# A change to a kernel

A Trainium2 kernel in Tile for eight cores. Each change is traced through the code before it is run; then its result is given, and at the end why.

## The inputs

From the reference program:

~~~python
D_MODEL = 1024
BATCH = 1
SEQ = 1024
DEPTH = 1
GRID_W = 64
CTX_LEN = 256
EPS = 1e-6
HY_WIDTH = D_MODEL // 2
HY_ORDER = 2
SHORT_CONV = 3
FILT_BANDS = 8
FILT_EMB = 1 + 2 * FILT_BANDS
FILT_HIDDEN = 64
DECAY_TARGET = 1e-2
FAST_DECAY_PCT = 0.3
SLOW_DECAY_PCT = 1.5
NA_HEADS = 8
NA_HEAD_DIM = 64
NA_WIDTH = NA_HEADS * NA_HEAD_DIM
NA_WIN_H = 8
NA_WIN_W = 16
NA_COL_BLOCK = 16
NA_COL_BAND = 32
N_EXPERTS = 16
EC_CAPACITY = 2
D_FF_EXPERT = 2816
COL_Q = 3 * HY_WIDTH
COL_K = COL_Q + NA_WIDTH
COL_V = COL_K + NA_WIDTH
COL_G_HY = COL_V + NA_WIDTH
COL_G_NA = COL_G_HY + D_MODEL
P_IN = COL_G_NA + D_MODEL
kernel_name = 'hybrid_hyena_natten_ec_dit_block'
~~~

The reference program's inputs, by name, type and shape, before any split over the cores:

~~~text
x: bfloat16 [1, 1024, 1024]
c: bfloat16 [1, 1024]
ctx: bfloat16 [1, 256, 1024]
c_ctx: bfloat16 [1024]
w_mod: bfloat16 [1, 1024, 6144]
b_mod: bfloat16 [1, 6144]
norm1_g: bfloat16 [1, 1024]
norm2_g: bfloat16 [1, 1024]
w_in: bfloat16 [1, 1024, 5120]
b_in: bfloat16 [1, 5120]
hy_short_w: bfloat16 [1, 3, 1536]
hy_short_b: bfloat16 [1, 1536]
hy_skip: bfloat16 [1, 2, 512]
filt_w1: bfloat16 [1, 17, 64]
filt_b1: bfloat16 [1, 64]
filt_w2: bfloat16 [1, 64, 64]
filt_b2: bfloat16 [1, 64]
filt_w3: bfloat16 [1, 64, 2048]
filt_freq: bfloat16 [1, 64]
na_rpb: bfloat16 [1, 8, 15, 31]
w_branch_hy: bfloat16 [1, 512, 1024]
w_branch_na: bfloat16 [1, 512, 1024]
w_out: bfloat16 [1, 1024, 1024]
w_router: bfloat16 [1, 1024, 16]
w_gate: bfloat16 [1, 16, 1024, 2816]
w_up: bfloat16 [1, 16, 1024, 2816]
w_down: bfloat16 [1, 16, 2816, 1024]
final_g: bfloat16 [1024]
~~~

## The kernel

This version passes the check below. Parts that the changes do not touch are left out, as marked.

~~~python
import math
from contextlib import ExitStack
import numpy as np
import ml_dtypes
import concourse.bass as bass
import concourse.tile as tile
from concourse import mybir
from concourse.kernels.custom_comms.mesh import (
    tile_mesh_allgather_device,
    tile_mesh_alltoall_device,
)
F32 = mybir.dt.float32
BF = mybir.dt.bfloat16
ACT = mybir.ActivationFunctionType
OP = mybir.AluOpType
AX = mybir.AxisListType
GROUPS = [list(range(8))]
L8 = ("core_a", "core_b", "hbm")
EPS = 1e-6
NEG = -1.0e30
def dbg(tc, name, ap):
    pass
def input_shard_spec():
    return {
        "w_mod": (None, None, L8),
        "b_mod": (None, L8),
        "hy_skip": (None, None, L8),
        "na_rpb": (None, L8, None, None),
        "w_gate": (None, L8, None, None),
        "w_up": (None, L8, None, None),
        "w_down": (None, L8, None, None),
    }
# ... lines 33 to 59 left out
def _ivm(s):
    return 16 + 2 * s + (2 if s > 3 else 0)
def _feats():
    L = 1024
    pos = np.arange(L, dtype=np.float64)
    t = pos / (L - 1)
    om = 2.0 * math.pi * pos / L
    bands = np.linspace(1e-4, 7, 8)
    ang = om[:, None] * bands[None]
    return np.concatenate([t[:, None], np.cos(ang), -np.sin(ang)], -1).T.astype(np.float32).copy()
def _deltas():
    mx = math.log(1e-2) / 0.3
    mn = math.log(1e-2) / 1.5
    d = -np.abs(np.linspace(mn, mx, 512)) / 1023.0
    return np.tile(d.reshape(8, 1, 64), (1, 128, 1)).astype(np.float32)
def _nat_consts():
    bf = ml_dtypes.bfloat16
    G = np.zeros((31, 127), np.float32)
# ... lines 78 to 90 left out
def kernel(tc, ins, outs):
# ... lines 92 to 105 left out
    iota_d = nc.inline_tensor(np.tile(np.arange(128), (128, 1)).astype(ml_dtypes.bfloat16), name="iota_tab")
# ... lines 107 to 114 left out
    def psum_phase(bufs):
        if "es" in ps_state:
            ps_state["es"].close()
        ps_state["es"] = ExitStack()
        ps_state["pool"] = ps_state["es"].enter_context(tc.psum_pool(name="psp", bufs=1))
        ps_state["bufs"] = bufs
    PS_WIDE = dict(mm=2, tp=2, na=1)
    PS_CONV = dict(mm=1, tp=1, na=2)
    cvp = es.enter_context(tc.psum_pool(name="cvp", bufs=1))
    psum_phase(PS_WIDE)
    def bank(tag, dt=F32):
        n = 2 if tag == "na" else 1
        pool, bufs = (cvp, 2) if tag == "cv" else (ps_state["pool"], ps_state["bufs"][tag])
        return pool.tile([128, (512 if dt == F32 else 1024) * n], dt, name=tag + "_ps", tag=tag, bufs=bufs)
    wg, wu, wd = ins["w_gate"], ins["w_up"], ins["w_down"]
    chunks, loads = {}, []
    FGS = [(4 * i, min(4, 22 - 4 * i)) for i in range(6)]
    order = []
    for e in range(2):
        for i in range(6):
            order += [(e, "g", i), (e, "u", i)]
        order += [(e, "d", i) for i in range(6)]
    wpools = {}
    SLOTS = ["A"] * 2 + ["B"] * 8 + ["C"] * 3
    SYNC = mybir.DependencyInfo(mybir.DependencyClass.Sync, mybir.DependencyReason.DATA)
    NOSYNC = mybir.DependencyInfo(mybir.DependencyClass.NoSync, mybir.DependencyReason.DATA)
    def load_next(after=()):
        i = len(loads)
        e, kind, fg = order[i]
        f0, nf = FGS[fg]
        t = wpools[SLOTS[i % 13]].tile([128, 4096], BF, name="wch", tag="wch")
        if kind == "d":
            v = t[:, 0 : 1024 * nf].rearrange("p (f n) -> p f n", f=nf)
            src = wd[0, e, 128 * f0 : 128 * (f0 + nf), :].rearrange("(f p) n -> p f n", p=128)
        else:
            v = t[:, 0 : 1024 * nf].rearrange("p (k n) -> p k n", k=8)
            src = (wg if kind == "g" else wu)[0, e, :, 128 * f0 : 128 * (f0 + nf)].rearrange("(k p) n -> p k n", p=128)
        ins_ = nc.sync.dma_start(out=v, in_=src)
        for a in after:
            tc.add_manual_dep(ins_.ins, a.ins.name, SYNC)
        loads.append(ins_)
        chunks[order[i]] = v
    id32 = keep.tile([128, 128], F32, name="id32")
    id16 = keep.tile([128, 128], BF, name="id16")
    cols = keep.tile([128, 51], F32, name="cols")
    modall = keep.tile([128, 8, 12], F32, name="modall")
    sc = keep.tile([128, 64], F32, name="sc")
    gT = keep.tile([128, 16, 128], F32, name="gT")
    wr = keep.tile([128, 8, 16], BF, name="wr")
    GWt = {}
    GWt["wrs"] = keep.tile([128, 8, 16], F32, name="wrs")
    GWt["lgB"] = keep.tile([128, 16], F32, name="lgB")
    triU = keep.tile([128, 128], F32, name="triU")
    io128 = keep.tile([128, 128], BF, name="io128")
    ones16 = keep.tile([128, 128], BF, name="ones16")
    mhalf = keep.tile([128, 1], F32, name="mhalf")
    zero16 = keep.tile([128, 128], BF, name="zero16")
    triB = keep.tile([128, 128], BF, name="triB")
# ... lines 173 to 180 left out
    xTo = T1.tile([128, 8, 128], BF, name="xTo")
    wloads = []
    N1, N2, FG, BG, BO, SW, SB = 0, 8, 16, 24, 40, 43, 49
    fbv = E2.tile([3, 2, 64], BF, name="fbv")
    for i, nm in enumerate(("filt_b1", "filt_b2", "filt_freq")):
        nc.gpsimd.dma_start(out=fbv[i : i + 1, 0, :], in_=ins[nm][:])
    nc.vector.tensor_copy(fbv[:, 1, :], fbv[:, 0, :])
    gt = pC.tile([31, 127], BF, name="gt")
    nc.gpsimd.dma_start(out=gt[:], in_=g_d[:])
    maskt = pC.tile([128, 64], BF, name="maskt")
    nc.gpsimd.dma_start(out=maskt[:], in_=mask_d[:])
    rpb = pC.tile([15, 31], BF, name="rpb")
    nc.gpsimd.dma_start(out=rpb[:], in_=ins["na_rpb"][0, 0])
    vecA = T1.tile([22, 128], BF, name="vecA")
    vecB = T1.tile([51, 128], BF, name="vecB")
    nc.gpsimd.memset(vecB[:], 0.0)
    rows = lambda t: t.rearrange("(k p) -> k p", p=128)
    drow = E2.tile([128, 64], F32, name="drow")
    nc.sync.dma_start(out=drow[:], in_=delt_d[bass.ds(pid, 1)].rearrange("a p o -> (a p) o"))
    tpos = E2.tile([128, 8], F32, name="tpos")
# ... lines 201 to 205 left out
    wmod = T1.tile([128, 8, 768], BF, name="wmod", tag="wm")
    nc.sync.dma_start(out=wmod[:], in_=ins["w_mod"][0].rearrange("(k p) n -> p k n", p=128))
    xt = T1.tile([128, 8, 1024], BF, name="xt", tag="t16")
# ... lines 209 to 213 left out
    featT = E2b.tile([17, 1024], F32, name="featT", tag="fe")
    fw1 = E2.tile([17, 64], BF, name="fw1")
    fw2 = E2.tile([128, 64], BF, name="fw2")
    fw3 = E2.tile([128, 4, 64], BF, name="fw3")
# ... lines 218 to 226 left out
    skrow = E2.tile([1, 128], BF, name="skrow")
# ... lines 228 to 248 left out
    wraw = T1a.tile([128, 8, 384], BF, name="wraw")
# ... lines 250 to 252 left out
    dfw = pC.tile([128, 16, 128], F32, name="dfw")
    nc.sync.dma_start(out=dfw[:], in_=dft_d[:, 0:16])
    ctxt = T1a.tile([128, 2, 1024], BF, name="ctxt", tag="ctxt")
# ... lines 256 to 263 left out
    with tc.high_priority():
        pv = bank("tp", BF)
        nc.tensor.transpose(pv[:, 0:22], vecA[:], id16[0:22, 0:22])
        colsA = T1.tile([128, 22], F32, name="colsA")
        nc.vector.tensor_copy(colsA[:], pv[:, 0:22])
        csig = T1.tile([128, 16], F32, name="csig")
        nc.scalar.activation(csig[:], colsA[:, 0:16], ACT.Tanh, scale=0.5)
        nc.vector.tensor_scalar(csig[:], csig[:], 0.5, 0.5, OP.mult, OP.add)
        nc.vector.tensor_mul(csig[:], csig[:], colsA[:, 0:16])
        csp = T1.tile([128, 8, 2, 2], BF, name="csp")
# ... lines 274 to 283 left out
        modown = T1.tile([128, 6, 2], F32, name="modown")
        modt = T1.tile([128, 6, 2, 2], F32, name="modt")
        nc.vector.tensor_copy(modt[:].rearrange("p a b c -> p (a b c)"), pm[:, 0:24])
        nc.vector.tensor_add(modown[:], modt[:, :, :, 0], modt[:, :, :, 1])
        mo_ = nc.vector.tensor_add(modown[:], modown[:], colsA[:, 16:22].unsqueeze(2).to_broadcast([128, 6, 2]))
    tile_mesh_allgather_device(
        tc, modall[:], modown[:].rearrange("p a b -> p (a b)"), "R p f -> S p R f", replica_groups=GROUPS
    )
    for ld in wloads:
        tc.add_manual_dep(ld.ins, mo_.ins.name, SYNC)
    mod = modall[:].rearrange("p r (a b) -> p (r a) b", b=2)
    def mcol(j, w=0):
        return mod[:, j, w : w + 1]
    dec = E2.tile([128, 8, 64], F32, name="dec")
    for b in range(8):
        nc.scalar.activation(dec[:, b], drow[:], ACT.Exp, scale=tpos[:, b : b + 1])
    fbc = E2.tile([128, 3], F32, name="fbc")
    pfb = bank("tp", BF)
    nc.tensor.transpose(pfb[:, 0:3], fbv[:].rearrange("a h n -> a (h n)"), id16[0:3, 0:3])
    nc.vector.tensor_copy(fbc[:], pfb[:, 0:3])
    fw1f = E2.tile([17, 64], F32, name="fw1f")
    nc.vector.tensor_copy(fw1f[:], fw1[:])
    fw2f = E2.tile([128, 64], F32, name="fw2f")
    nc.gpsimd.tensor_copy(fw2f[:], fw2[:])
    TWO_PI_HI = 6.28125
    TWO_PI_LO = 2 * math.pi - 6.28125
    MAGIC = 12582912.0
    def sin_layer(mms, bcol, name):
        h = E2.tile([128, 512], F32, name=name)
        ps = bank("mm")
        for g, (w, m) in enumerate(mms):
            nc.tensor.matmul(ps[64 * g : 64 * g + 64, :], w, m, start=True, stop=True)
        nc.vector.tensor_scalar(h[:], ps[:], fbc[:, bcol : bcol + 1], fbc[:, 2:3], OP.add, OP.mult)
        kk = E2.tile([128, 512], F32, name="kk", tag="kk")
# ... lines 318 to 326 left out
    xT = T1a.tile([128, 8, 1024], BF, name="xT")
    cT = T1a.tile([128, 8, 256], BF, name="cT")
    ssq = T1.tile([128, 10], F32, name="ssq")
    junk = T1.tile([128, 1024], BF, name="junk", tag="junk")
    def xsrc(b):
        return xt[:, b, :] if b < 8 else ctxt[:, b - 8, :]
    def xpose(b):
        ptt = bank("tp", BF)
        for k in range(8):
            nc.tensor.transpose(ptt[:, 128 * k : 128 * k + 128], xsrc(b)[:, 128 * k : 128 * k + 128], id16[:])
        dst = xT[:, :, 128 * b : 128 * b + 128] if b < 8 else cT[:, :, 128 * (b - 8) : 128 * (b - 8) + 128]
        (nc.vector.tensor_copy if b in (1, 4, 7) else nc.scalar.copy)(dst, ptt[:].rearrange("p (k t) -> p k t", k=8))
    def sumsq(b):
        nc.scalar.activation(junk[:], xsrc(b), ACT.Square, accum_out=ssq[:, b : b + 1])
    for b in range(8):
        xpose(b)
    h2h = E2.tile([128, 512], BF, name="h2h")
    h2l = E2.tile([128, 512], BF, name="h2l")
    nc.scalar.copy(h2h[:], h2f[:])
    nc.vector.tensor_sub(h2l[:], h2f[:], h2h[:])
    FU = E2.tile([128, 2, 8, 128], F32, name="FU")
    FUv = FU[:].rearrange("p a b (o n) -> p a b o n", o=2)
    for q in range(4):
        ps = bank("cv")
        for i in range(2):
            b = 2 * q + i
            g = 64 * (b // 4)
            for m, h_ in enumerate((h2h, h2l)):
                nc.tensor.matmul(
                    ps[:, 256 * i : 256 * i + 256], h_[g : g + 64, 128 * (b % 4) : 128 * (b % 4) + 128],
# ... lines 357 to 367 left out
    Fs = E2.tile([128, 8, 128], F32, name="Fs")
    fl3 = lambda t: t.rearrange("p b n -> p (b n)")
    nc.vector.tensor_add(Fs[:], FU[:, 0], FU[:, 1])
    nc.gpsimd.tensor_sub(FU[:, 0], FU[:, 0], FU[:, 1])
    pv = bank("na", BF)
    nc.tensor.transpose(pv[:, 0:51], vecB[:], id16[0:51, 0:51])
    nc.vector.tensor_copy(cols[:], pv[:, 0:51])
# ... lines 375 to 377 left out
    shp = T1.tile([128, 8, 2, 2], BF, name="shp")
    nc.vector.tensor_copy(shp[:, :, :, 0], mod[:, 0:8, :])
    nc.vector.tensor_sub(shp[:, :, :, 1], mod[:, 0:8, :], shp[:, :, :, 0])
    Whi = T1a.tile([128, 8, 384], BF, name="Whi")
    Wlo = T1a.tile([128, 8, 384], BF, name="Wlo")
    for k in range(8):
        nc.scalar.activation(Whi[:, k], wraw[:, k], ACT.Copy, scale=sc[:, k : k + 1])
        nc.vector.scalar_tensor_tensor(Wlo[:, k], wraw[:, k], sc[:, k : k + 1], Whi[:, k], OP.mult, OP.subtract)
    pz = bank("na")
    for g in range(3):
        for k in range(8):
# ... lines 389 to 392 left out
    zbt = T1.tile([128, 3, 2, 2], F32, name="zbt")
    nc.vector.tensor_copy(zbt[:].rearrange("p a b c -> p (a b c)"), pz[:, 0:12])
    zb = pC.tile([128, 3, 2], F32, name="zb")
    nc.vector.tensor_add(zb[:], zbt[:, :, :, 0], zbt[:, :, :, 1])
    nc.vector.tensor_add(zb[:], zb[:], cols[:, BO : BO + 3].unsqueeze(2).to_broadcast([128, 3, 2]))
    nzb = T1.tile([128, 3], F32, name="nzb")
    nc.vector.tensor_scalar(nzb[:], zb[:, :, 0], -1.0, None, OP.mult)
    swc = T1.tile([128, 2], F32, name="swc")
# ... lines 401 to 406 left out
    z3 = T1.tile([128, 3, 1026], F32, name="z3", tag="t16")
    zA, zB, zC = z3[:, 0], z3[:, 1], z3[:, 2]
    QQ = pC.tile([128, 1024], BF, name="QQ")
    KH = pC.tile([128, 1280], BF, name="KH")
    KL = pC.tile([128, 1280], BF, name="KL")
    vT_ = pC.tile([128, 1280], BF, name="vT_")
    uA = T1.tile([128, 1024], F32, name="uA", tag="wm")
    uB = T1.tile([64, 1024], F32, name="uB", tag="uB")
    vT = pC.tile([128, 8, 64], F32, name="vT")
    x1t = pC.tile([128, 8, 64], F32, name="x1t")
    x2t = pC.tile([128, 8, 64], F32, name="x2t")
    rr = T1.tile([128, 10], F32, name="rr")
    hbg = keep.tile([128, 16], F32, name="hbg")
    nc.vector.tensor_scalar(hbg[:], cols[:, BG : BG + 16], 0.5, None, OP.mult)
    rB = T1a.tile([128, 1280], F32, name="rB")
    def proj(g, hf, tag, ps=None):
        po = ps[:, 512 * hf : 512 * hf + 512] if ps is not None else None
        if ps is None:
            ps = bank(tag)
            po = ps[:]
        for i in range(16):
            k = i % 8
            w = (Whi if i < 8 else Wlo)[:, k, 128 * g : 128 * g + 128]
            nc.tensor.matmul(po, w, xT[:, k, 512 * hf : 512 * hf + 512], start=i == 0, stop=i == 15)
        return ps
    def zevac(ps, g, hf):
        o = 1 if g < 2 else 0
        sl = slice(o + 512 * hf, o + 512 * hf + 512)
        z = (zA, zB, zC)[g]
        nc.vector.tensor_mul(z[:, sl], ps, rB[:, 512 * hf : 512 * hf + 512])
    def shortconv(g, z, u, P):
        w0 = SW + 3 * g
        V = nc.vector
        V.tensor_copy(z[:, 0:1], nzb[:, g : g + 1])
        V.tensor_copy(z[:, 1025:1026], nzb[:, g : g + 1])
        nc.scalar.activation(
            u[:], z[0:P, 1:1025], ACT.Identity, bias=swc[0:P, g : g + 1], scale=cols[0:P, w0 + 1 : w0 + 2]
        )
        for d, o in ((0, 0), (2, 2)):
            w = cols[0:P, w0 + d : w0 + d + 1]
            V.scalar_tensor_tensor(u[:], z[0:P, o : o + 1024], w, u[:], OP.mult, OP.add)
    def row_stats(b0, b1, tag="na"):
        r_ = rr[:, b0:b1]
        nc.vector.tensor_scalar(r_, ssq[:, b0:b1], 1.0 / 1024, EPS, OP.mult, OP.add)
# ... lines 451 to 470 left out
        ps = bank("mm")
# ... lines 472 to 477 left out
    for hf in range(2):
        zevac(proj(2, hf, "tp")[:], 2, hf)
    for b in (8, 9):
        xpose(b)
        sumsq(b)
    row_stats(8, 10, "tp")
    Wc = T1a.tile([128, 8, 2, 128], BF, name="Wc", tag="ctxt")
    ct_ = T1.tile([128, 256], F32, name="ct_")
    wct = T1.tile([128, 8, 128], F32, name="wct", tag="hxf")
# ... lines 487 to 494 left out
    def stage1_even(U, A, B, A0, A8, tmp):
        V = nc.vector
# ... lines 497 to 512 left out
    def stage1_odd(U, A, B, tmp, t2):
        V = nc.vector
        p2, m2 = tmp[:, 2], tmp[:, 6]
        X = t2[:, 0:4]
# ... lines 517 to 522 left out
        E = t2[:, 8:16]
# ... lines 524 to 535 left out
    KR = pC.tile([128, 8, 2, 128], F32, name="KR")
    KW = pC.tile([128, 8, 128], F32, name="KW")
    ftmp = E2b.tile([128, 12, 128], F32, name="ftmp", tag="ftmp")
    ft2w = E2b.tile([128, 18, 128], F32, name="ft2", tag="ft2")
    ft2 = ft2w[:, 0:16]
    for part, U in ((0, Fs[:]), (1, FU[:, 0])):
        fe = E2b.tile([128, 2, 4, 128], F32, name="fe", tag="fe")
        fo = E2b.tile([128, 2, 4, 128], F32, name="fo", tag="fo")
# ... lines 544 to 576 left out
    zq = T1.tile([128, 1], F32, name="zq")
    kf = T1.tile([128, 1280], F32, name="kf", tag="wm")
# ... lines 579 to 590 left out
    div = E2b.tile([128, 18, 128], F32, name="div", tag="ft2")
# ... lines 592 to 594 left out
    qf = T1.tile([128, 1024], F32, name="qf", tag="uB")
    ql = T1.tile([128, 1024], BF, name="ql", tag="junk")
    bc8 = lambda t: t.unsqueeze(2).to_broadcast([128, 8, 128])
    G = nc.gpsimd
    hxf = T1.tile([128, 8, 128], F32, name="hxf", tag="hxf")
    def f_hxf():
        G.tensor_mul(hxf[:], xTo[:], rBo[:].unsqueeze(1).to_broadcast([128, 8, 128]))
        G.tensor_mul(hxf[:], hxf[:], bc8(sc[:, 0:8]))
        G.tensor_add(hxf[:], hxf[:], bc8(mod[:, 0:8, 0]))
    def f_hx():
        hxh = NAp.tile([128, 8, 128], BF, name="hxh")
        hxl = NAp.tile([128, 8, 128], BF, name="hxl")
        st["hx"] = (hxh, hxl)
        nc.scalar.copy(hxh[:], hxf[:])
        G.tensor_sub(hxl[:], hxf[:], hxh[:])
    def f_x2():
        shortconv(1, zB, uB, 64)
        ps = bank("mm")
        for b in range(8):
            nc.tensor.transpose(ps[:, 64 * b : 64 * b + 64], uB[:, 128 * b : 128 * b + 128], id32[0:64, 0:64])
        nc.scalar.copy(x2t[:], ps[:].rearrange("p (b n) -> p b n", b=8))
    def f_q():
        nc.scalar.activation(qf[hs], zB[hs, 1:1025], ACT.Identity, bias=zq[hs], scale=0.125)
        nc.scalar.copy(QQ[hs], qf[hs])
        nc.gpsimd.tensor_sub(ql[hs], qf[hs], QQ[hs])
        nc.sync.dma_start(out=QQ[lw], in_=ql[hs])
    def f_gate(q):
        def f():
# ... lines 623 to 633 left out
            for i in range(4):
                j = 4 * q + i
                nc.scalar.activation(
                    gT[:, j], ps[:, 128 * i : 128 * i + 128], ACT.Tanh, bias=hbg[:, j : j + 1], scale=0.5
                )
            nc.gpsimd.tensor_scalar(gT[:, 4 * q : 4 * q + 4], gT[:, 4 * q : 4 * q + 4], 0.5, 0.5, OP.mult, OP.add)
        return f
    def f_vtk():
        ps = bank("tp", BF)
        for b in range(10):
            nc.tensor.transpose(
                ps[:, 64 * b : 64 * b + 64], vT_[hs, 128 * b : 128 * b + 128], id16[hs, 64:128]
            )
        nc.vector.tensor_copy(vtk[:], ps[:, 0:512].rearrange("p (b n) -> p b n", b=8))
        nc.vector.tensor_copy(vck[:], ps[:, 512:640].rearrange("p (b n) -> p b n", b=2))
    def f_gw():
        T2c_s.close()
        E2b_s.close()
        T1_s.close()
        wpools["A"] = es.enter_context(tc.sbuf_pool(name="wA", bufs=2))
        GW = G_s.enter_context(tc.sbuf_pool(name="GW", bufs=1))
        for nm in ("RCh", "RCn"):
            GWt[nm] = GW.tile([128, 8, 128], BF, name=nm)
        for nm in ("WH", "WN", "WO"):
            GWt[nm] = GW.tile([128, 8, 1024], BF, name=nm)
        GWt["mf"] = GW.tile([128, 8, 128], F32, name="mf")
        GWt["mt"] = GW.tile([128, 4, 128], F32, name="mt")
        GWt["mh"] = GW.tile([128, 8, 128], BF, name="mh")
        GWt["ml"] = GW.tile([128, 8, 128], BF, name="ml")
        GWt["xo"] = GW.tile([128, 1024], BF, name="xo")
# ... lines 664 to 670 left out
    def hl_send(src, rc, tg):
        snd = NAp.tile([128, 8, 128], BF, name="snd_" + tg, tag="snd")
        hl = NAp.tile([128, 8, 2, 64], BF, name="hl_" + tg, tag="hl")
        nc.scalar.copy(hl[:, :, 0, :], src[:])
        nc.vector.tensor_sub(hl[:, :, 1, :], src[:], hl[:, :, 0, :])
        pt_ = bank("cv" if tg == "h" else "tp", BF)
        for b in range(8):
            nc.tensor.transpose(pt_[:, 128 * b : 128 * b + 128], hl[:, b].rearrange("p a n -> p (a n)"), id16[:])
        nc.vector.tensor_copy(snd[:], pt_[:].rearrange("p (b t) -> p b t", b=8))
        if tg == "h":
            f_gw()
        tile_mesh_alltoall_device(tc, GWt[rc][:], snd[:], replica_groups=GROUPS)
    def f_merge(W_, rc, q, tag):
        ps = bank(tag)
        for i in range(4):
            j = 4 * q + i
            for R in range(8):
                nc.tensor.matmul(
                    ps[:, 128 * i : 128 * i + 128], GWt[W_][:, R, 128 * j : 128 * j + 128],
                    GWt[rc][:, R], start=R == 0, stop=R == 7,
                )
        return ps[:].rearrange("p (i t) -> p i t", i=4)
    def f_ma(q):
        def f():
            sl = slice(4 * q, 4 * q + 4)
            nc.vector.tensor_mul(GWt["mf"][:, sl], f_merge("WH", "RCh", q, "cv"), gT[:, sl])
        return f
    G_s = ExitStack()
    st = {}
    def f_na_a(b):
        def f():
# ... lines 702 to 706 left out
            Tf = Tt[:].rearrange("p j k -> p (j k)")[:, 64 * j0 : 64 * j0 + nk]
            pss = bank("na")
            qs = slice(128 * b, 128 * b + 128)
            for lo_, hi_, k0 in ((0, 512, 64 * kr0), (512, nk, 64 * kr0 + 512), (nk, nk + 256, 1024)):
# ... lines 711 to 718 left out
            mx = NAp.tile([128, 1], F32, name="mx", tag="mx", bufs=2)
            nc.vector.reduce_max(mx[:], pss[:, 0 : nk + 256], AX.X, negate=True)
            Pm = NAp.tile([128, 832], BF, name="Pm", tag="Pm", bufs=2)
            sm = NAp.tile([128, 1], F32, name="sm", tag="sm", bufs=2)
# ... lines 723 to 725 left out
    def f_na_b(b):
        def f():
# ... lines 728 to 734 left out
            for i in range(2):
                segs.append((nk + 128 * i, 128, vck[:, i, :]))
            ptp = bank("tp", BF)
            for i, (s0, n, _) in enumerate(segs):
                nc.tensor.transpose(ptp[0:n, 128 * i : 128 * i + 128], Pm[:, s0 : s0 + n], id16[:])
            PT = NAp.tile([128, 7, 128], BF, name="PT", tag="PT", bufs=2)
            if interior:
# ... lines 742 to 747 left out
            po_ = bank("cv")[:, 0:64]
            for i, (s0, n, vv) in enumerate(segs):
                nc.tensor.matmul(po_, PT[0:n, i, :], vv, start=i == 0, stop=i == len(segs) - 1)
            nc.scalar.activation(nat[:, b, :], po_, ACT.Copy, scale=sm[:, 0:1])
        return f
    def long_conv(U, o, mulT, Y):
        V = nc.vector
        tmp = T2.tile([128, 12, 64], F32, name="ctmp", tag="ctmp")
        t2 = T2.tile([128, 16, 64], F32, name="ct2", tag="ct2")
        TR = [T2.tile([128, 4, 3, 64], F32, name="TR%d" % g, tag="TR%d" % g) for g in range(2)]
        YT = E2b.tile([128, 2, 4, 3, 64], F32, name="YT", tag="ftmp")
        YT = [YT[:, g] for g in range(2)]
        ZZ = E2b.tile([128, 2, 4, 2, 64], F32, name="ZZ", tag="fo")
        ZZ = [ZZ[:, g] for g in range(2)]
# ... lines 762 to 782 left out
        def pointwise(g, P):
            T = T2.tile([128, 2, 4, 2, 64], F32, name="pwt", tag="pwt")
            V.tensor_mul(T[:, 0], P, KR[:, 4 * g : 4 * g + 4, :, ko])
            V.tensor_mul(T[:, 1], P, KW[:, 4 * g : 4 * g + 4, ko].unsqueeze(2).to_broadcast([128, 4, 2, 64]))
            V.tensor_sub(YT[g][:, :, 0], T[:, 0, :, 0], T[:, 1, :, 1])
            V.tensor_add(YT[g][:, :, 1], T[:, 1, :, 0], T[:, 0, :, 1])
            V.tensor_scalar(YT[g][:, :, 2], YT[g][:, :, 0], -1.0, None, OP.mult)
# ... lines 790 to 816 left out
        cw = T2.tile([128, 16, 64], F32, name="cw", tag="ct2")
# ... lines 818 to 824 left out
        q8 = E2b.tile([128, 16, 64], F32, name="q8", tag="fe")
# ... lines 826 to 833 left out
        S_p = T2.tile([128, 2, 2, 64], F32, name="S_p", tag="S_p")
        S_m = T2.tile([128, 2, 2, 64], F32, name="S_m", tag="S_m")
# ... lines 836 to 868 left out
    y1 = T2.tile([128, 8, 64], F32, name="y1")
    y2 = T2.tile([128, 8, 64], F32, name="y2")
    for _ in long_conv(vT, 0, x1t, y1):
        pass
    pB = bank("na")
    for hf in range(2):
        proj(1, hf, None, pB)
        zevac(pB[:, 512 * hf : 512 * hf + 512], 1, hf)
    f_q()
    rpT = pC.tile([31, 16], BF, name="rpT")
    TB0 = pC.tile([128, 16, 64], BF, name="T0")
    TB1 = pC.tile([128, 16, 64], BF, name="T1")
    vtk = pC.tile([128, 8, 64], BF, name="vtk")
    vck = pC.tile([128, 2, 64], BF, name="vck")
    def f_tb():
        prp = bank("tp", BF)
        nc.tensor.transpose(prp[0:31, 0:15], rpb[:], id16[0:15, 0:15])
        nc.vector.memset(rpT[:], 0.0)
        nc.scalar.copy(rpT[:, 0:15], prp[0:31, 0:15])
        nc.gpsimd.memset(TB0[:], 0.0)
        for half in range(2):
            ps = bank("tp")
            nc.tensor.matmul(
                ps[0:64, :], id16[:, 0:64], maskt[:, 32 * half : 32 * half + 32].unsqueeze(2).to_broadcast([128, 32, 16]),
# ... lines 893 to 906 left out
    vrow = T1.tile([32, 128], F32, name="vrow")
    vcol = T1.tile([128, 4, 8], F32, name="vcol")
    for i, c_ in enumerate((mod[:, 16:24, 0], sc[:, 16:24], mod[:, 24:32, 0], mod[:, 40:48, 0])):
        nc.gpsimd.tensor_copy(vcol[:, i], c_)
    ps = bank("tp")
    nc.tensor.transpose(ps[0:32, 0:128], vcol[:].rearrange("p a b -> p (a b)"), id32[:])
    nc.scalar.copy(vrow[:], ps[0:32, 0:128])
    drp = es.enter_context(tc.tile_pool(name="drp", bufs=1, space=bass.MemoryType.DRAM))
    drow_ = drp.tile([4, 1024], F32, name="drow_")
    nc.gpsimd.dma_start(out=drow_[:].rearrange("v (k p) -> (v k) p", p=128), in_=vrow[:])
    for i, nm in enumerate(("g1B", "s2B", "shB")):
        GWt[nm] = rowsP.tile([128, 1024], F32, name=nm, tag=nm)
# ... lines 919 to 923 left out
    for _ in cv2:
        pass
    nc.vector.tensor_copy(xTo[:], xT[:, :, bass.ds(pid_v * 128, 128)])
    rBo = T1.tile([128, 128], F32, name="rBo")
# ... lines 928 to 933 left out
    nat = NAp.tile([128, 8, 64], F32, name="nat")
    wgt = NAp.tile([128, 8, 2048], BF, name="wgt")
    def ld_wgt(h):
        nc.sync.dma_start(
            out=wgt[:, :, 1024 * h : 1024 * h + 1024],
            in_=w_in[0, :, 3072 + 1024 * h : 4096 + 1024 * h].rearrange("(k p) n -> p k n", p=128),
        )
# ... lines 941 to 958 left out
    ps = bank("mm")
# ... lines 960 to 974 left out
    h2all = keepB.tile([128, 8, 1024], BF, name="h2all")
    x1k = keepB.tile([128, 1024], F32, name="x1k")
    wpools["B"] = es.enter_context(tc.sbuf_pool(name="wB", bufs=8, side="right"))
    for i in range(6):
        load_next([loads[-2]])
    mf, mt, mh, ml = (GWt[n] for n in ("mf", "mt", "mh", "ml"))
    T3_s = ExitStack()
    T3 = T3_s.enter_context(tc.sbuf_pool(name="T3", bufs=1))
    for q in range(2):
        sl = slice(4 * q, 4 * q + 4)
        nc.vector.tensor_mul(mt[:], f_merge("WN", "RCn", q, "mm"), gT[:, 8 + 4 * q : 12 + 4 * q])
        nc.vector.tensor_add(mf[:, sl], mf[:, sl], mt[:])
        last = nc.scalar.copy(mh[:, sl], mf[:, sl])
        nc.vector.tensor_sub(ml[:, sl], mf[:, sl], mh[:, sl])
    dbg(tc, "mf", mf)
    x1T = T3.tile([128, 8, 128], F32, name="x1T")
    lst = T3.tile([128, 4], F32, name="lst")
    plg = bank("na")
    h2tok = keepB.tile([128, 1024], BF, name="h2tok")
    h2f_ = GWt["mf"][:].rearrange("p a b -> p (a b)")
    junk = T3.tile([128, 512], F32, name="junk2")
    pso = [bank(t) for t in ("cv", "cv", "tp")]
    WOP = [(0, 512), (512, 256), (768, 256)]
    terms = [(m, t_, k) for q in range(2) for m, t_ in ((0, mh), (1, ml)) for k in range(4 * q, 4 * q + 4)]
    def wo_mm(i, part):
        c0, w = WOP[i]
        for m, t_, k in terms[8 * part : 8 * part + 8]:
            nc.tensor.matmul(
                pso[i][:, 0:w], t_[:, k], GWt["WO"][:, k, c0 : c0 + w],
                start=(m, k) == (0, 0), stop=(m, k) == (1, 7),
            )
    def wo_res(i):
        c0, w = WOP[i]
        hs_ = slice(c0, c0 + w)
        nc.vector.tensor_mul(x1k[:, hs_], pso[i][:, 0:w], GWt["g1B"][:, hs_])
        nc.vector.tensor_add(x1k[:, hs_], x1k[:, hs_], GWt["xo"][:, hs_])
        nc.scalar.activation(junk[:, 0:w], x1k[:, hs_], ACT.Square, accum_out=lst[:, i : i + 1])
        nc.gpsimd.tensor_mul(h2f_[:, hs_], x1k[:, hs_], GWt["s2B"][:, hs_])
    def wo_log(i):
        c0, w = WOP[i]
        n, k0 = w // 128, c0 // 128
        ps = bank("mm")
        for j in range(n):
            k = k0 + j
            nc.tensor.transpose(ps[:, 128 * j : 128 * j + 128], x1k[:, 128 * k : 128 * k + 128], id32[:])
        nc.vector.tensor_copy(x1T[:, k0 : k0 + n], ps[:, 0:w].rearrange("p (i t) -> p i t", i=n))
        for k in range(k0, k0 + n):
            nc.tensor.matmul(plg[:, 0:16], x1T[:, k], GWt["wrs"][:, k], start=k == 0, stop=k == 7)
    wo_mm(0, 0)
    wo_mm(0, 1)
    wo_res(0)
    wo_mm(1, 0)
    wo_mm(1, 1)
    wo_res(1)
    wo_mm(2, 0)
    wo_log(0)
    wo_mm(2, 1)
    wo_res(2)
    wo_log(1)
    wo_log(2)
    dbg(tc, "x1T", x1T)
    def rms_cols(ss, r):
        for i in range(1, ss.shape[1]):
            nc.vector.tensor_add(r, ss[:, 0:1] if i == 1 else r, ss[:, i : i + 1])
        nc.vector.tensor_scalar(r, r, 1.0 / 1024, EPS, OP.mult, OP.add)
        nc.gpsimd.tensor_tensor(r, r, mhalf[:], OP.pow)
    r2 = lst[:, 3:4]
    rms_cols(lst[:, 0:3], r2)
    affr = keep.tile([128, 8, 2], F32, name="affr")
    aff = T3.tile([128, 8, 2], F32, name="aff")
    affv = aff[:].rearrange("p a b -> p (a b)")
    lmx = T3.tile([128, 1], F32, name="lmx")
    lsm = T3.tile([128, 1], F32, name="lsm")
    nc.vector.scalar_tensor_tensor(affv, plg[:, 0:16], r2, GWt["lgB"][:], OP.mult, OP.add)
    nc.vector.reduce_max(lmx[:], affv, AX.X, negate=True)
    nc.scalar.activation(affv, affv, ACT.Exp, bias=lmx[:, 0:1], accum_out=lsm[:])
    nc.vector.reciprocal(lsm[:], lsm[:])
    fin = nc.vector.tensor_scalar(affv, affv, lsm[:, 0:1], None, OP.mult)
    dbg(tc, "aff", aff)
    tile_mesh_alltoall_device(tc, affr[:], aff[:], replica_groups=GROUPS)
    h2i = nc.vector.scalar_tensor_tensor(h2tok[:], h2f_, r2, GWt["shB"][:], OP.mult, OP.add)
    tc.add_manual_dep(h2i.ins, fin.ins.name, NOSYNC)
    tile_mesh_allgather_device(tc, h2all[:], h2tok[:], "R p f -> S p R f", replica_groups=GROUPS)
    T3_s.close()
    G_s.close()
    wpools["C"] = es.enter_context(tc.sbuf_pool(name="wC", bufs=3))
    post = es.enter_context(tc.sbuf_pool(name="post", bufs=1))
    aB = post.tile([128, 2, 1024], F32, name="aB", tag="p8")
    def bcast(e):
        ps = bank("na") if e else None
        for q in range(2):
            pq = ps[:, 512 * q : 512 * q + 512] if e else bank("mm")[:]
            for i in range(4):
                t_ = nc.tensor.transpose(
                    pq[:, 128 * i : 128 * i + 128], affr[:, 4 * q + i, e : e + 1].to_broadcast([128, 128]), id32[:]
                )
            nc.scalar.copy(aB[:, e, 512 * q : 512 * q + 512], pq)
        return t_
    with tc.high_priority():
        got_aff = bcast(0)
    for i in range(len(order) - len(loads)):
        load_next([got_aff] if i < 1 else [loads[-2]])
    affh = post.tile([128, 8, 2, 2], BF, name="affh")
    ST = post.tile([128, 2, 1024], BF, name="ST")
    g2B = rowsP.tile([128, 1024], F32, name="g2B", tag="g1B")
    fgB = rowsP.tile([128, 1024], BF, name="fgB", tag="s2B")
    nc.gpsimd.dma_start(out=g2B[:], in_=drow_[3:4, :].to_broadcast([128, 1024]))
    nc.gpsimd.dma_start(out=fgB[:], in_=ins["final_g"][:].unsqueeze(0).to_broadcast([128, 1024]))
    gsl = post.tile([128, 2], F32, name="gsl")
    xeT = [post.tile([128, 8, 128], BF, name="xe%d" % e) for e in range(2)]
    SSt = [post.tile([128, 8, 128], BF, name="SS%d" % e, tag="SS%d" % e) for e in range(2)]
    def rank(e):
        cnt = bank("cv")
        te = post.tile([128, 8, 128], BF, name="te", tag="te")
        for b in range(8):
            nc.gpsimd.tensor_scalar(te[:, b], aB[:, e, 128 * b : 128 * b + 128], affr[:, b, e : e + 1], None, OP.is_equal)
        nc.gpsimd.tensor_mul(te[:], te[:], triB[:].unsqueeze(1).to_broadcast([128, 8, 128]))
        nc.tensor.matmul(cnt[:, 0:8], zero16[:], ones16[:, 0:8], start=True, stop=False)
        for b in range(8):
            s_ = affr[:, b, e : e + 1]
            cm = post.tile([128, 1024], BF, name="cm", tag="cm", bufs=3)
            n = 128 * b + 128
            nc.vector.tensor_scalar(cm[:, 0:n], aB[:, e, 0:n], s_, None, OP.is_lt)
            if b < 7:
                nc.vector.tensor_scalar(cm[:, n:1024], aB[:, e, n:], s_, None, OP.is_le)
            for c in range(8):
                nc.tensor.matmul(cnt[:, c : c + 1], cm[:, 128 * c : 128 * c + 128], ones16[:, 0:1], start=False, stop=False)
        for b in range(8):
            nc.tensor.matmul(cnt[:, b : b + 1], te[:, b], ones16[:, 0:1], start=False, stop=b == 7)
        rk = post.tile([128, 8], F32, name="rk", tag="rk", bufs=2)
        nc.vector.tensor_copy(rk[:], cnt[:, 0:8])
        for b in range(8):
            nc.vector.tensor_scalar(SSt[e][:, b], io128[:], rk[:, b : b + 1], None, OP.is_equal)
    def slots(e):
        ps = bank("tp", BF)
        for b in range(8):
            nc.tensor.transpose(ps[:, 128 * b : 128 * b + 128], SSt[e][:, b], id16[:])
        nc.vector.tensor_copy(ST[:, e], ps[:])
    def gather(e):
        SS = SSt[e]
        for q in range(2):
            ps = bank("mm")
            for i in range(4):
                k = 4 * q + i
                for b in range(8):
                    nc.tensor.matmul(
                        ps[:, 128 * i : 128 * i + 128], h2all[:, b, 128 * k : 128 * k + 128], SS[:, b],
                        start=b == 0, stop=b == 7,
                    )
            nc.scalar.copy(xeT[e][:, 4 * q : 4 * q + 4], ps[:].rearrange("p (i n) -> p i n", i=4))
        pg = bank("tp")
        for b in range(8):
            nc.tensor.matmul(pg[:, 0:2], SS[:, b], affh[:, b, e], start=b == 0, stop=b == 7)
        gs2 = post.tile([128, 2], F32, name="gs2", tag="gs2")
        nc.vector.tensor_copy(gs2[:], pg[:, 0:2])
        nc.vector.tensor_add(gsl[:, e : e + 1], gs2[:, 0:1], gs2[:, 1:2])
    nc.vector.tensor_copy(affh[:, :, :, 0], affr[:])
    nc.vector.tensor_sub(affh[:, :, :, 1], affr[:], affh[:, :, :, 0])
    with tc.high_priority():
        rank(0)
        gather(0)
    bcast(1)
    rank(1)
    slots(0)
    dbg(tc, "ST", ST)
    hT = [post.tile([128, 22, 128], BF, name="hT", tag="hT") for e in range(2)]
    yS = rowsP.tile([128, 2, 1024], BF, name="yS", tag="shB")
    def gate_up(e, i):
        f0, nf = FGS[i]
        pgt, put = bank("mm"), bank("cv")
        for kind, ps in (("g", pgt), ("u", put)):
            w = chunks[(e, kind, i)]
            for f in range(nf):
                for k in range(8):
                    nc.tensor.matmul(
                        ps[:, 128 * f : 128 * f + 128], w[:, k, 128 * f : 128 * f + 128], xeT[e][:, k],
                        start=k == 0, stop=k == 7,
                    )
        gsb = post.tile([128, 512], F32, name="gsb", tag="gsb", bufs=2)
        nc.scalar.activation(gsb[:, 0 : 128 * nf], pgt[:, 0 : 128 * nf], ACT.Silu)
        nc.vector.tensor_mul(
            hT[e][:, f0 : f0 + nf].rearrange("p f t -> p (f t)"), gsb[:, 0 : 128 * nf], put[:, 0 : 128 * nf]
        )
    def down(e, i, dhs, pd):
        f0, nf = FGS[i]
        w = chunks[(e, "d", i)]
        for f in range(nf):
            for dh in dhs:
                nc.tensor.matmul(
                    pd[:, 512 * dh : 512 * dh + 512], hT[e][:, f0 + f], w[:, f, 512 * dh : 512 * dh + 512],
                    start=f0 + f == 0, stop=f0 + f == 21,
                )
    def yscale(e, dh, pd):
        hs_ = slice(512 * dh, 512 * dh + 512)
        nc.vector.scalar_tensor_tensor(yS[:, e, hs_], pd[:, hs_], gsl[:, e : e + 1], g2B[:, hs_], OP.mult, OP.mult)
    for i in range(6):
        gate_up(0, i)
    gather(1)
    slots(1)
    pd0 = bank("na")
    for i in range(6):
        down(0, i, (0, 1), pd0)
    for dh in range(2):
        yscale(0, dh, pd0)
    for i in range(6):
        gate_up(1, i)
    pd1 = bank("na")
    h2v = h2all[:].rearrange("p a b -> p (a b)")
    COL = [(0, 512), (512, 256), (768, 256)]
    PT2 = [h2v[:, 8 * c0 : 8 * (c0 + w)].rearrange("p (s n) -> p s n", s=8) for c0, w in COL]
    RC2 = [
        post.tile([128, 8, w], BF, name="RC2_%d" % i, **({"tag": "p8"} if i == 0 else {}))
        for i, (c0, w) in enumerate(COL)
    ]
    lst2 = post.tile([128, 4], F32, name="lst2")
    xf = rowsP.tile([128, 1024], F32, name="xf", tag="g1B")
    jk2 = post.tile([128, 512], F32, name="jk2", tag="gsb", bufs=2)
    ztok = post.tile([128, 1024], BF, name="ztok")
    zw = [wpools["C"].tile([128, 4096], BF, name="zw", tag="wch") for _ in range(2)]
    zv = [zw[0][:], zw[1][:, 0:2048], zw[1][:, 2048:4096]]
    zall = [v.rearrange("p (r n) -> p r n", r=8) for v in zv]
    rall = post.tile([128, 8, 1], F32, name="rall")
    ov = out[0].rearrange("(r p) d -> p r d", p=128)
    def down_cols(i, fis):
        c0, w = COL[i]
        for fi in fis:
            f0, nf = FGS[fi]
            for f in range(nf):
                nc.tensor.matmul(
                    pd1[:, c0 : c0 + w], hT[1][:, f0 + f], chunks[(1, "d", fi)][:, f, c0 : c0 + w],
                    start=f0 + f == 0, stop=f0 + f == 21,
                )
        if 5 not in fis:
            return
        cs = slice(c0, c0 + w)
        nc.vector.scalar_tensor_tensor(yS[:, 1, cs], pd1[:, cs], gsl[:, 1:2], g2B[:, cs], OP.mult, OP.mult)
    def combine(i):
        c0, w = COL[i]
        n = 512 // w
        for g in range(0, 8, n):
            ps = bank(("mm", "cv")[g // n % 2])
            for j in range(n):
                for e in range(2):
                    nc.tensor.matmul(
                        ps[:, w * j : w * j + w], ST[:, e, 128 * (g + j) : 128 * (g + j) + 128],
                        yS[:, e, c0 : c0 + w], start=e == 0, stop=e == 1,
                    )
            (nc.scalar.copy if g // n % 2 else nc.vector.tensor_copy)(
                PT2[i][:, g : g + n], ps[:].rearrange("p (j n) -> p j n", j=n)
            )
        tile_mesh_alltoall_device(tc, RC2[i][:], PT2[i], replica_groups=GROUPS)
    def own_sum(i):
        c0, w = COL[i]
        cs = slice(c0, c0 + w)
        ps = bank("tp")
        for R in range(8):
            nc.tensor.matmul(ps[:, 0:w], id16[:], RC2[i][:, R], start=R == 0, stop=R == 7)
        nc.vector.tensor_add(xf[:, cs], ps[:, 0:w], x1k[:, cs])
        nc.scalar.activation(jk2[:, 0:w], xf[:, cs], ACT.Square, accum_out=lst2[:, i : i + 1])
        nc.vector.tensor_mul(ztok[:, cs], xf[:, cs], fgB[:, cs])
        tile_mesh_allgather_device(tc, zall[i], ztok[:, cs], "R p f -> S p R f", replica_groups=GROUPS)
    down_cols(0, range(4))
    down_cols(1, range(4))
    down_cols(0, (4, 5))
    down_cols(1, (4, 5))
    combine(0)
    down_cols(2, range(6))
    combine(1)
    combine(2)
    for i in range(3):
        own_sum(i)
    r3 = lst2[:, 3:4]
    rms_cols(lst2[:, 0:3], r3)
    tile_mesh_allgather_device(tc, rall[:], r3, "R p f -> S p R f", replica_groups=GROUPS)
    for r in range(8):
        for i, (c0, w) in enumerate(COL):
            dst = h2all[:, r, c0 : c0 + w]
            if r % 3 == 2:
                nc.scalar.activation(dst, zall[i][:, r], ACT.Copy, scale=rall[:, r])
            else:
                nc.vector.tensor_scalar(dst, zall[i][:, r], rall[:, r], None, OP.mult)
        nc.sync.dma_start(out=ov[:, r], in_=h2all[:, r])
    ps_state["es"].close()
    es.close()
~~~

## The check

Each version is built for the chip and then run in the instruction-level simulator with its race detector on. The run must end, and the outputs must be finite and agree with the reference within bounds. A version can fail by a data race, a semaphore race, a deadlock, NaN or inf, wrong values, a read of memory that it has not written, or a refusal by the build. The simulator fills memory that was never written with NaN and refuses most reads of bytes that still belong to an earlier tile. Tile gives a tile its slot at its first write; tiles of one tag take their slots in the order in which the code first writes them, while other ready work may be reordered; a deadlock over slots is found when the kernel is built.

## Change 1, to the kernel above

~~~diff
--- before.py
+++ after.py
@@ -1178,7 +1178,6 @@
         yscale(0, dh, pd0)
     for i in range(6):
         gate_up(1, i)
-    pd1 = bank("na")
     h2v = h2all[:].rearrange("p a b -> p (a b)")
     COL = [(0, 512), (512, 256), (768, 256)]
     PT2 = [h2v[:, 8 * c0 : 8 * (c0 + w)].rearrange("p (s n) -> p s n", s=8) for c0, w in COL]
@@ -1189,11 +1188,12 @@
     lst2 = post.tile([128, 4], F32, name="lst2")
     xf = rowsP.tile([128, 1024], F32, name="xf", tag="g1B")
     jk2 = post.tile([128, 512], F32, name="jk2", tag="gsb", bufs=2)
-    ztok = post.tile([128, 1024], BF, name="ztok")
-    zw = [wpools["C"].tile([128, 4096], BF, name="zw", tag="wch") for _ in range(2)]
-    zv = [zw[0][:], zw[1][:, 0:2048], zw[1][:, 2048:4096]]
-    zall = [v.rearrange("p (r n) -> p r n", r=8) for v in zv]
-    rall = post.tile([128, 8, 1], F32, name="rall")
+    ztok = post.tile([128, 512], BF, name="ztok")
+    ztok1 = post.tile([128, 514], BF, name="ztok1")
+    zw = wpools["C"].tile([128, 4096], BF, name="zw", tag="wch")
+    zall0 = zw[:].rearrange("p (r n) -> p r n", r=8)
+    zall1 = post.tile([128, 8, 514], BF, name="zall1")
+    pdt = [bank("tp")[:], bank("tp")[:, 0:256], bank("na")[:, 0:256]]
     ov = out[0].rearrange("(r p) d -> p r d", p=128)
     def down_cols(i, fis):
         c0, w = COL[i]
@@ -1201,17 +1201,17 @@
             f0, nf = FGS[fi]
             for f in range(nf):
                 nc.tensor.matmul(
-                    pd1[:, c0 : c0 + w], hT[1][:, f0 + f], chunks[(1, "d", fi)][:, f, c0 : c0 + w],
+                    pdt[i], hT[1][:, f0 + f], chunks[(1, "d", fi)][:, f, c0 : c0 + w],
                     start=f0 + f == 0, stop=f0 + f == 21,
                 )
         if 5 not in fis:
             return
         cs = slice(c0, c0 + w)
-        nc.vector.scalar_tensor_tensor(yS[:, 1, cs], pd1[:, cs], gsl[:, 1:2], g2B[:, cs], OP.mult, OP.mult)
-    def combine(i):
+        nc.vector.scalar_tensor_tensor(yS[:, 1, cs], pdt[i], gsl[:, 1:2], g2B[:, cs], OP.mult, OP.mult)
+    def combine(i, s0=0, s1=8):
         c0, w = COL[i]
         n = 512 // w
-        for g in range(0, 8, n):
+        for g in range(s0, s1, n):
             ps = bank(("mm", "cv")[g // n % 2])
             for j in range(n):
                 for e in range(2):
@@ -1222,17 +1222,18 @@
             (nc.scalar.copy if g // n % 2 else nc.vector.tensor_copy)(
                 PT2[i][:, g : g + n], ps[:].rearrange("p (j n) -> p j n", j=n)
             )
-        tile_mesh_alltoall_device(tc, RC2[i][:], PT2[i], replica_groups=GROUPS)
+        if s1 == 8:
+            tile_mesh_alltoall_device(tc, RC2[i][:], PT2[i], replica_groups=GROUPS)
     def own_sum(i):
         c0, w = COL[i]
         cs = slice(c0, c0 + w)
-        ps = bank("tp")
+        ps = bank("na")
         for R in range(8):
             nc.tensor.matmul(ps[:, 0:w], id16[:], RC2[i][:, R], start=R == 0, stop=R == 7)
         nc.vector.tensor_add(xf[:, cs], ps[:, 0:w], x1k[:, cs])
         nc.scalar.activation(jk2[:, 0:w], xf[:, cs], ACT.Square, accum_out=lst2[:, i : i + 1])
-        nc.vector.tensor_mul(ztok[:, cs], xf[:, cs], fgB[:, cs])
-        tile_mesh_allgather_device(tc, zall[i], ztok[:, cs], "R p f -> S p R f", replica_groups=GROUPS)
+        z = ztok1[:, c0 - 512 : c0 - 512 + w] if i else ztok[:]
+        nc.vector.tensor_mul(z, xf[:, cs], fgB[:, cs])
     down_cols(0, range(4))
     down_cols(1, range(4))
     down_cols(0, (4, 5))
@@ -1240,19 +1241,27 @@
     combine(0)
     down_cols(2, range(6))
     combine(1)
-    combine(2)
-    for i in range(3):
-        own_sum(i)
+    combine(2, 0, 4)
+    own_sum(0)
+    combine(2, 4, 8)
+    tile_mesh_allgather_device(tc, zall0, ztok[:], "R p f -> S p R f", replica_groups=GROUPS)
+    own_sum(1)
+    own_sum(2)
     r3 = lst2[:, 3:4]
     rms_cols(lst2[:, 0:3], r3)
-    tile_mesh_allgather_device(tc, rall[:], r3, "R p f -> S p R f", replica_groups=GROUPS)
+    nc.vector.tensor_copy(ztok1[:, 512:513], r3)
+    nc.vector.tensor_sub(ztok1[:, 513:514], r3, ztok1[:, 512:513])
+    tile_mesh_allgather_device(tc, zall1[:], ztok1[:], "R p f -> S p R f", replica_groups=GROUPS)
+    rall = post.tile([128, 8], F32, name="rall")
+    nc.vector.tensor_add(rall[:], zall1[:, :, 512], zall1[:, :, 513])
     for r in range(8):
-        for i, (c0, w) in enumerate(COL):
-            dst = h2all[:, r, c0 : c0 + w]
+        r3 = rall[:, r : r + 1]
+        for c0, z in ((0, zall0), (512, zall1)):
+            dst = h2all[:, r, c0 : c0 + 512]
             if r % 3 == 2:
-                nc.scalar.activation(dst, zall[i][:, r], ACT.Copy, scale=rall[:, r])
+                nc.scalar.activation(dst, z[:, r, 0:512], ACT.Copy, scale=r3)
             else:
-                nc.vector.tensor_scalar(dst, zall[i][:, r], rall[:, r], None, OP.mult)
+                nc.vector.tensor_scalar(dst, z[:, r, 0:512], r3, None, OP.mult)
         nc.sync.dma_start(out=ov[:, r], in_=h2all[:, r])
     ps_state["es"].close()
     es.close()
~~~

### Trace

**Step 1. The diff, hunk by hunk.**
- Hunk 1 removes `pd1 = bank("na")`, a two-bank PSUM tile.
- Hunk 2 narrows `ztok` to 512 columns and adds `ztok1` [128, 514]. It takes one `zw` from `wC` in place of two, adds `zall1` [128, 8, 514] in `post`, and adds `pdt` (two "tp" tiles, one "na" tile).
- Hunk 3 points the matmuls and the `yS` evacuation at `pdt[i]`, and gives `combine` a range `s0`, `s1`.
- Hunk 4 triggers the all-to-all only when `s1 == 8`. `own_sum` moves to "na", writes `ztok` or `ztok1`, and no longer gathers.
- Hunk 5 splits `combine(2)` around `own_sum(0)` and gathers twice in place of four times. The statistic travels as two BF16 columns, is rebuilt in `rall` [128, 8], and the final scaling is rewritten.

**Step 2. Do the new PSUM tiles get slots?** The first trips are `down_cols(0, range(4))` and `down_cols(1, range(4))`. `pdt[0]` is first written with `start=True` at fi=0, f=0. `pdt[1]` is first written before `pdt[0]` is read, because that read comes only in `down_cols(0, (4, 5))`. In traced order two "tp" tiles are therefore live at once.

`PS_WIDE` gives tp=2, and `PS_CONV` gives tp=1. Under the second, the write of `pdt[1]` would wait for the release of `pdt[0]`, which is only traced behind it. The switch back after the convolution phase is not printed, so the active setting cannot be read directly. The printed tail never holds two "tp" tiles at once by necessity, so it does not decide this either. The constants do fit the hardware in both settings: 2+2+2 plus 2 for "cv" is 8 banks, and 1+1+4+2 is 8. The matter stays open, with no printed line that shows a failure.

**Step 3. Do the "na" tiles cross?** `pd0` is read by `yscale(0, dh, pd0)` before `pdt[2]` is first written in `down_cols(2, range(6))`. `pdt[2]` is read by the `yS` instruction at the end of that call. The `ps = bank("na")` of `own_sum(0)` is first written later. With one slot the sequence is pd0, pdt[2], own_sum 0, 1, 2, each released by a read that needs nothing later. It closes on the `if 5 not in fis: return` line, since fis=range(6) reaches the read.

**Step 4. Accumulation bits.** The Trainium skill's PSUM page says a first matmul clears the bits over the whole bank for the quadrants written. Groups 0 and 1 are interleaved: 0 with fi 0..3, 1 with fi 0..3, 0 with 4 and 5, 1 with 4 and 5. They are separate tiles, and PSUM tiles are padded to a bank, so the start of group 1 cannot clear group 0. The last matmul has f0+f = 20+1 = 21, giving `stop`. The widths 512, 256, 256 match `c0 : c0 + w`. No bits are lost.

**Step 5. `combine` in two halves.** For i=2, w=256 and n=2. The first half runs g=0 (g//n=0, "mm") and g=2 (1, "cv"). The second runs g=4 (2, "mm") and g=6 (3, "cv"). `PT2[2]` slots 0..7 are all written before the one all-to-all. For i=0 and 1 the defaults give s1=8, so their exchange still fires. `PT2` lies in `h2all`, whose last earlier reader is `gather(1)`, traced before.

**Step 6. Can `own_sum(0)` between the halves cause a cross-core wait?** Its matmuls need `RC2[0]`, filled by the exchange of `combine(0)`. Every core triggers that before `own_sum(0)`, and nothing in `combine(0)` depends on `combine(2, 4, 8)`. TensorE may idle, but no cycle forms. All cores trace the collectives in one order: a2a 0, 1, 2, gather 0, gather 1.

**Step 7. Who writes `ztok1` and `ztok`?** For i=1 the slice is `c0 - 512` = 0 to 256. For i=2 it is 256 to 512. Column 512 is the BF16 copy of `r3`, and column 513 is `r3` minus that copy. All 514 columns are written before the gather. `ztok` is written whole by i=0, and its gather follows `own_sum(0)`. Fully covered.

**Step 8. The gathered statistic.** `r3` is `lst2[:, 3:4]`, written by `rms_cols` from columns 0..2, which three ACTIVATEs fill. High plus low BF16 keeps about 16 bits, ample beside a BF16 product. `zall1[:, :, 512]` is [128, 8], matching `rall[:]`. The rebind of `r3` in the loop follows all its uses. `rall[:, r : r + 1]` is an fp32 [128, 1] scalar, legal for both ScalarE and VectorE. The first trip (r=0, VectorE), a middle one (r=5, ScalarE) and the last (r=7, VectorE) each write columns 0..511 and 512..1023. `z[:, r, 0:512]` excludes the two statistic columns.

**Step 9. The single `zw`.** `wC` holds chunks 10, 11, 12, then 23, 24, 25. The next tile takes the slot of chunk 23, which is (1, "u", 2), last read in `gate_up(1, 2)`. That is long before the gather, and Tile orders the release. The view is 8 × 512 = 4096 columns, exact.

**Step 10. SBUF space.** Per partition, `post` holds 46816 bytes apart from the changed tiles:
- p8 8192, affh 64, ST 4096, gsl 32
- xe 4096, SS 4096, te 2048, cm 6144
- rk 64, gs2 32, hT 5632, gsb 4096
- the two smaller RC2 tiles 8192, lst2 32

Added: `ztok` 1024, `ztok1` 1028 padded to 1056, `zall1` 8224, `rall` 32. That makes 57152, a growth of 8256.

Weights are 13 × 8192 = 106496. The printed `keep` tiles sum to 12352, `keepB` is 16384+4096+2048 = 22528, and `rowsP` is 12288. The total is 210816. The SBUF page gives 224 less 16 KiB, or about 208 KiB, so about 2,000 bytes remain. Any unprinted live tile would narrow this; on the printed lines it fits.

**Step 11. New operands.** The `yS` instruction has one PSUM tensor, `pdt[i]`, with `g2B` and `gsl` in SBUF. GpSimd touches no PSUM. A row of `ztok1` is 1028 bytes, BF16 aligned. The neighbouring final writes to `h2all` follow the all-to-all sends through tile dependencies; `rall` also depends on the second gather.

**Step 12. Weighing.** No certain fault was found. Two margins remain: two "tp" tiles live in traced order, which the wide PSUM setting would hold if the unprinted switch restores it, and about 2,000 bytes of SBUF. The riskiest new access is the write of `pdt[1]` beside an open `pdt[0]`. `PS_WIDE = dict(mm=2, tp=2, na=1)` closes it if that setting is active. The forecast is that the version passes, with a deadlock over "tp" or a space refusal as the remaining risks.

Verdict before the run: it passes the check (chance of passing: 74 in 100).

### Result

The version passed the check.

## Why change 1 passed

A near version produced NaN or inf:

~~~text
concourse.bass_interp.WorkerFailure: Worker process crashed during simulation: 5 (exit code 1), 6 (exit code 1)
Worker 5 raised bass_rust.NonfiniteError: ztok1_3475 has 1 nan elements, 0.0015199416342412452%
(The other workers' errors are in this exception's `raised`, and on stderr.)
~~~

From that version to this one:

~~~diff
--- before.py
+++ after.py
@@ -1248,8 +1248,13 @@
     own_sum(1)
     own_sum(2)
-    rms_cols(lst2[:, 0:3], ztok1[:, 512:514].bitcast(F32))
+    r3 = lst2[:, 3:4]
+    rms_cols(lst2[:, 0:3], r3)
+    nc.vector.tensor_copy(ztok1[:, 512:513], r3)
+    nc.vector.tensor_sub(ztok1[:, 513:514], r3, ztok1[:, 512:513])
     tile_mesh_allgather_device(tc, zall1[:], ztok1[:], "R p f -> S p R f", replica_groups=GROUPS)
+    rall = post.tile([128, 8], F32, name="rall")
+    nc.vector.tensor_add(rall[:], zall1[:, :, 512], zall1[:, :, 513])
     for r in range(8):
-        r3 = zall1[:, r, 512:514].bitcast(F32)
+        r3 = rall[:, r : r + 1]
         for c0, z in ((0, zall0), (512, zall1)):
             dst = h2all[:, r, c0 : c0 + 512]
~~~

The place most easily broken is the route of the fp32 statistic through the BF16 tile `ztok1`. These lines keep it right: `nc.vector.tensor_copy(ztok1[:, 512:513], r3)` and `nc.vector.tensor_sub(ztok1[:, 513:514], r3, ztok1[:, 512:513])`. Both columns are then finite BF16 numbers, and `nc.vector.tensor_add(rall[:], zall1[:, :, 512], zall1[:, :, 513])` rebuilds the value in fp32, to about 16 bits.

The near version wrote `ztok1[:, 512:514].bitcast(F32)`, which leaves the two halves of an fp32 word in two BF16 columns. The half with the low mantissa bits is arbitrary, and all ones in its BF16 exponent field with a nonzero fraction reads as NaN.

The message fits. `ztok1` has 128 × 514 = 65792 elements, and one of them is 0.00152 percent. Workers 5 and 6 crashed, as a data-dependent bit pattern would allow. The message names neither the column nor the instruction, but the element must be such a low half: columns 0 to 511 are written alike in the version that passed, and the high half of a finite fp32 value, which keeps its exponent field, cannot read as NaN.

The deciding rule comes from the message: the elements are tested as BF16, the type in which the gather reads `ztok1[:]`. By the code the bitcast bytes were a valid fp32 value, and the gather only moves them, so a chip would likely have been unharmed (not run).

For the other exposed place, `pdt[0]` and `pdt[1]` open together in traced order, the build found the "tp" slots it needed.

The trace in hindsight. Steps 7 and 8 decided it: all 514 columns of `ztok1` are written before the gather, and the statistic travels as a BF16 copy plus remainder. Neither step asked whether those columns are finite as BF16, the point on which the near version failed.

The space sum of step 10 recounts to 210816 bytes with about 2,000 left, and the chunk in step 9 recounts to (1, "u", 2).

The pass settles the two open doubts for the build: there is no deadlock over "tp", and the tiles fit. Step 2 rested on the unprinted switch of the PSUM setting, and step 10 on the assumption that no unprinted tile is live. The trace named no second fault.

To carry over. When an fp32 value is packed into spare columns of a BF16 tile, check whether the stored columns are finite as BF16: a bitcast leaves raw halves that can read as NaN, while a rounded copy plus its remainder does not for an ordinary finite value.
